# A change to a kernel

A Trainium2 kernel in Tile. Each change is traced through the code before it is run; then its result is given, and at the end why.

## The inputs

From the reference program:

~~~python
D_MODEL = 1024
BATCH = 1
SEQ = 1024
DEPTH = 2
DEC_BATCH = 8
DEC_SEQ = 4
PAST_LEN = 1024
PAGE_SIZE = 128
N_MIXERS = 2
N_SWA = (DEPTH + 1) // 2
N_GDN = DEPTH // 2
SWA_HEADS = 16
SWA_KV_HEADS = 4
SWA_HEAD_DIM = 64
SWA_GROUP = SWA_HEADS // SWA_KV_HEADS
WINDOW = 128
SWA_BLOCK = WINDOW
SWA_Q_W = SWA_HEADS * SWA_HEAD_DIM
SWA_KV_W = SWA_KV_HEADS * SWA_HEAD_DIM
SWA_IN_W = 2 * SWA_Q_W + 2 * SWA_KV_W
SWA_SCALE = SWA_HEAD_DIM ** -0.5
GDN_QK_HEADS = 8
GDN_V_HEADS = 16
GDN_HEAD_DIM = 128
GDN_K_W = GDN_QK_HEADS * GDN_HEAD_DIM
GDN_V_W = GDN_V_HEADS * GDN_HEAD_DIM
GDN_CONV = 4
GDN_CONV_CH = 2 * GDN_K_W + GDN_V_W
GDN_IN_W = GDN_CONV_CH + GDN_V_W + 2 * GDN_V_HEADS
GDN_CHUNK = 64
EPS = 1e-6
kernel_name = 'hybrid_swa_sink_gdn_adaln_step'
_drawn_inputs = setup_inputs
def setup_inputs(seed: int = 0) -> dict:
    key = jax.random.key(seed)
    ks = jax.random.split(key, 24)
    f32 = jnp.float32
    def nrm(k, shape, s):
        return s * jax.random.normal(k, shape, f32)
    w_buf = min(WINDOW, PAST_LEN)
    dt = jnp.exp(jax.random.uniform(ks[17], (N_GDN, GDN_V_HEADS), f32, math.log(1e-3), math.log(1e-1)))
    return {
        'x_prompt': nrm(ks[0], (BATCH, SEQ, D_MODEL), 1.0),
        'x_sample': nrm(ks[1], (DEC_BATCH, DEC_SEQ, D_MODEL), 1.0),
        'cache_swa_k': nrm(ks[2], (N_SWA, DEC_BATCH, w_buf, SWA_KV_HEADS, SWA_HEAD_DIM), 1.0),
        'cache_swa_v': nrm(ks[3], (N_SWA, DEC_BATCH, w_buf, SWA_KV_HEADS, SWA_HEAD_DIM), 1.0),
        'state_gdn_conv': nrm(ks[4], (N_GDN, DEC_BATCH, GDN_CONV - 1, GDN_CONV_CH), 1.0),
        'state_gdn_s': nrm(ks[5], (N_GDN, DEC_BATCH, GDN_V_HEADS, GDN_HEAD_DIM, GDN_HEAD_DIM), 0.1),
        'c_prompt': nrm(ks[6], (BATCH, D_MODEL), 1.0),
        'c_sample': nrm(ks[7], (DEC_BATCH, D_MODEL), 1.0),
        'norm_g': 1.0 + nrm(ks[8], (DEPTH, D_MODEL), 0.02),
        'w_mod': nrm(ks[9], (DEPTH, D_MODEL, 3 * D_MODEL), 0.5 * D_MODEL ** -0.5),
        'b_mod': nrm(ks[10], (DEPTH, 3 * D_MODEL), 0.01),
        'swa_w_in': nrm(ks[11], (N_SWA, D_MODEL, SWA_IN_W), D_MODEL ** -0.5),
        'swa_sinks': nrm(ks[12], (N_SWA, SWA_HEADS), 0.5),
        'swa_w_out': nrm(ks[13], (N_SWA, SWA_Q_W, D_MODEL), SWA_Q_W ** -0.5),
        'gdn_w_in': nrm(ks[14], (N_GDN, D_MODEL, GDN_IN_W), D_MODEL ** -0.5),
        'gdn_conv_w': nrm(ks[15], (N_GDN, GDN_CONV, GDN_CONV_CH), GDN_CONV ** -0.5),
        'gdn_a_log': jnp.log(jax.random.uniform(ks[16], (N_GDN, GDN_V_HEADS), f32, 1.0, 16.0)),
        'gdn_dt_bias': dt + jnp.log(-jnp.expm1(-dt)),
        'gdn_o_norm_g': 1.0 + nrm(ks[18], (N_GDN, GDN_HEAD_DIM), 0.02),
        'gdn_w_out': nrm(ks[19], (N_GDN, GDN_V_W, D_MODEL), GDN_V_W ** -0.5),
        'final_norm_g': 1.0 + nrm(ks[20], (D_MODEL,), 0.02),
    }
def setup_inputs(seed=0):
    import zlib
    import numpy as np
    out = dict(_drawn_inputs(seed))
    spreads = {}
    factors = {'b_mod': 2.754, 'swa_sinks': 8.0, 'gdn_o_norm_g': 8.0, 'final_norm_g': 2.947}
    for name, (base, spread) in spreads.items():
        noise = np.random.default_rng([zlib.crc32(name.encode()), seed]).standard_normal(out[name].shape)
        drawn = base * np.exp(spread * noise) if base else spread * noise
        out[name] = __import__('jax').numpy.asarray(drawn.astype(out[name].dtype))
    for name, factor in factors.items():
        out[name] = (out[name] * factor).astype(out[name].dtype)
    return out
~~~

## The kernel

This version passes the check below. Parts that the changes do not touch are left out, as marked.

~~~python
import numpy as np
import concourse.bass as bass
import concourse.tile as tile
from concourse import mybir
F32 = mybir.dt.float32
F32R = mybir.dt.float32r
I32 = mybir.dt.int32
AF = mybir.ActivationFunctionType
ALU = mybir.AluOpType
AX = mybir.AxisListType
PSUM = bass.MemoryType.PSUM
DRAM = bass.MemoryType.DRAM
P = 128
D = 1024
KD = D // P
TP = 1024
NB = TP // P
DB = 8
DS = 4
TS = DB * DS
T = TP + TS
GRP = [(0, 384), (384, 768), (768, 1056)]
GW = 384
NEG = -1.0e30
EPS = 1e-6
HQ = 8
HV = 16
# ... lines 28 to 70 left out
        self.core, self.name, self.engine = core, name, getattr(core.nc, name)
# ... lines 72 to 148 left out
    def __init__(self, core, pool, bufs=1, since=0.0):
        self.core, self.pool, self.bufs, self.since = core, pool, bufs, since
    def tile(self, shape, dt, tag=None, name=None, bufs=None):
        bufs = bufs or self.bufs
        if tag is None:
            t = self.pool.tile(shape, dt, name=name)
        else:
            t = self.core.slot((id(self.pool), tag), bufs, self.pool.tile(shape, dt, tag=tag, name=name, bufs=bufs))
        self.core.used.setdefault(t.tensor.name, (self.since, "pool"))
        return t
# ... lines 159 to 179 left out
def body(tc, I, O, cst_ap, dbg=None):
# ... lines 181 to 188 left out
    dr = es.enter_context(tc.tile_pool(name="dr", bufs=1, space=DRAM))
# ... lines 190 to 196 left out
    ZB, VB, SB = 1, 3, 4
# ... lines 198 to 224 left out
    zo = [zp.tile([P, 4, T], F32, tag=f"zo{i}", name="zo") for i in range(2)]
# ... lines 226 to 304 left out
    def modulation_put(l, js, mT):
        w = 64 * len(js)
        mv = mT[:, 0:4 * w].rearrange("p (c r) -> p c r", r=w)
        for q, j in enumerate(js):
            bs = bT[:, 24 * l + 4 * j:24 * l + 4 * j + 4]
            bc = bT[:, 24 * l + 8 + 4 * j:24 * l + 12 + 4 * j]
            nc.vector.tensor_tensor(Sh[l][:, 4 * j:4 * j + 4, :], mv[:, :, 32 * q:32 * q + 9],
                                    bs.unsqueeze(2).to_broadcast([P, 4, 9]), ALU.add)
# ... lines 313 to 400 left out
    def weave(gen, name, hq=None):
# ... lines 402 to 482 left out
        w_raw.tiles = raws
# ... lines 484 to 502 left out
    hhi = hp.tile([P, KD, T], F32R, tag="hhi", name="hhi")
    hlo = hp.tile([P, KD, T], F32R, tag="hlo", name="hlo")
# ... lines 505 to 525 left out
    def turn_x(ts, dgs, after):
        for q, t in enumerate(ts):
            parts = P if t < NB else TS
            for kk in range(2):
                pt = psb(("pj3", "lg", "pj3", "lg", "pj3", "ob")[(2 * t + kk) % 6])
                for j in range(4):
                    k = kk * 4 + j
# ... lines 533 to 535 left out
                dst = zo[kk][:, :, t * P:t * P + parts]
                if kk == 0:
# ... lines 538 to 543 left out
    def shape_h(i):
        k0 = 4 * i
        for k in range(k0, k0 + 4):
            fu = xp.tile([P, TP], F32, tag="fu", name="fu", bufs=FB)
            sc, sh = Sc[0][:, k, 0:1], Sh[0][:, k, 0:1]
            for c0, c1 in ((0, 512), (512, TP)) if k == k0 else ((0, TP),):
                cs = slice(c0, c1)
                if k % 2 == 0:
                    nc.vector.tensor_scalar(fu[:, cs], zo[i][:, k - k0, cs], sc, sh, ALU.mult, ALU.add)
                else:
                    nc.scalar.activation(fu[:, cs], zo[i][:, k - k0, cs], AF.Identity, bias=sh, scale=sc)
                last = nc.scalar.copy(hhi[:, k, cs], fu[:, cs])
                (nc.vector if k % 2 == 0 else nc.gpsimd).tensor_sub(hlo[:, k, cs], fu[:, cs], f(hhi[:, k, cs]))
            if k == k0:
                ks, bc = slice(k0, k0 + 4), [P, 4, DB, DS]
                fs = xp.tile([P, 4, TS], F32, tag="fs", name="fs")
                f4 = fs.rearrange("p k (b t) -> p k b t", t=DS)
                nc.gpsimd.tensor_tensor(f4, zo[i][:, :, TP:T].rearrange("p k (b t) -> p k b t", t=DS),
                                        Sc[0][:, ks, 1:9].unsqueeze(3).to_broadcast(bc), ALU.mult)
                nc.gpsimd.tensor_tensor(f4, f4, Sh[0][:, ks, 1:9].unsqueeze(3).to_broadcast(bc), ALU.add)
                nc.gpsimd.tensor_copy(hhi[:, ks, TP:T], fs)
                nc.gpsimd.tensor_sub(hlo[:, ks, TP:T], fs, f(hhi[:, ks, TP:T]))
# ... lines 566 to 570 left out
    def first_half(i, p_, kks):
# ... lines 572 to 574 left out
        for kk in kks:
            k = 4 * i + kk
            for gi, (a, b) in enumerate(GRP):
                for n, (x, y) in enumerate(((hi, hhi), (hi, hlo), (lo, hhi))):
                    mm = nc.tensor.matmul(fps[p_][gi], x[:, kk, :], y[:, k, a:b], start=(k == 0 and n == 0),
# ... lines 580 to 623 left out
    if dbg is not None and "hT" in dbg:
        with tc.tile_pool(name="dbgp", bufs=1, side="right") as dp:
            hh = dp.tile([P, KD, T], F32, name="hh")
# ... lines 627 to 631 left out
    at = at_guard.__enter__()
    if True:
# ... lines 634 to 650 left out
        def keys_out(pr, ktk, kst):
            cs = slice(pr * P, (pr + 1) * P)
            nc.sync.dma_start(O["new_k_p"][0, 0].rearrange("s h d -> s (h d)")[:, cs], ktk)
            for b in range(DB):
                t_ = later(1)
                yield t_
                nc.sync.dma_start(nks[b, P - DS:P, cs], kst[b * DS:(b + 1) * DS, :])
# ... lines 658 to 666 left out
        def kproj(pr):
            khh, kll = ([at.tile([P, T], F32R, tag=f"{nm}{a}", name=nm) for a in range(2 * (1 - pr))] for nm in ("khh", "kll"))
# ... lines 669 to 675 left out
            def evac(gi, a0, b0, pj):
                if pr == 1 and gi == 0:
                    until(lambda: begun[0] >= 2 * NB)
                    zo[1] = zp.tile([P, 4, T], F32, tag="zo1", name="zo")
                    nc.parts.add(zo[1].tensor.name)
                    khh.extend(at.tile([P, T], F32R, tag=f"khh{a}", name=f"khh{a}") for a in range(2))
                    kll.extend(at.tile([P, T], F32R, tag=f"kll{a}", name=f"kll{a}") for a in range(2))
                for a in range(2):
                    own = slice(64 * a, 64 * a + 64)
                    oth = slice(64 - 64 * a, 128 - 64 * a)
                    src = pj[own]
                    nc.scalar.copy(khh[a][own, a0:b0], src)
                    nc.scalar.copy(khh[a][oth, a0:b0], src)
                    nc.vector.tensor_sub(kll[a][own, a0:b0], src, f(khh[a][own, a0:b0]))
                    nc.vector.tensor_sub(kll[a][oth, a0:b0], src, f(khh[a][own, a0:b0]))
                if gi == 2:
                    nc.scalar.copy(kx, pj[:, 896 - a0:1056 - a0])
                    for a in range(2):
                        nc.scalar.copy(kxs[:, 2 * pr + a, :], pj[64 * a:64 * a + 64, 1024 - a0:1056 - a0])
# ... lines 695 to 726 left out
        def qproj(pr, g):
            qs = []
            def evac(gi, a0, b0, pj):
                if gi == 0 and pr == 0 and g > 1:
                    if g == 2:
                        spare_.append(zp.tile([P, 4, T], F32R, tag="zo1", name="zq"))
                    qs.extend(spare_[0][:, 2 * (g % 2) + a, :] for a in range(2))
                elif gi == 0:
                    for a in range(2):
# ... lines 736 to 738 left out
                        qs.append(at.tile([P, T], F32R, tag="qs", name="qs", bufs=5))
                for a in range(2):
                    own = slice(64 * a, 64 * a + 64)
                    oth = slice(64 - 64 * a, 128 - 64 * a)
                    nc.scalar.activation(qs[a][own, a0:b0], pj[own], AF.Copy, scale=0.125)
                    nc.vector.scalar_tensor_tensor(qs[a][oth, a0:b0], pj[own], 0.125, f(qs[a][own, a0:b0]),
                                                   ALU.mult, ALU.subtract)
                    if gi == 2:
                        src = pj[own, 1024 - a0:1056 - a0].rearrange("p (b r t) -> p b r t", r=2, t=DS)
# ... lines 748 to 763 left out
        def attend_block(i, n, qs, khh, kll):
# ... lines 765 to 770 left out
            for gg in range(2):
# ... lines 772 to 776 left out
                for a in range(2):
                    o = lg[:, a * 256 + s0:(a + 1) * 256]
                    ks = slice((n - 1) * P + s0, (n + 1) * P)
# ... lines 780 to 838 left out
            ns = slice(n * P, (n + 1) * P)
# ... lines 840 to 854 left out
        def zproj(j):
            def evac(gi, a0, b0, pj):
                th = wb.tile([P, GW], F32, tag="th", name="th", bufs=2)[:, 0:b0 - a0]
                nc.scalar.activation(th, pj, AF.Tanh, scale=0.5)
                e = min(b0, TP)
                m = min(max(P * (attended[0] - NB * (j // 2)), a0), e)
                if m > a0:
                    n = m - a0
                    nc.vector.scalar_tensor_tensor(th[:, 0:n], th[:, 0:n], 1.0, pj[:, 0:n], ALU.add, ALU.mult)
                    zz = zo[j // 4][:, j % 4, a0:m]
                    nc.vector.scalar_tensor_tensor(zz, th[:, 0:n], 0.5, zz, ALU.mult, ALU.mult)
                if m < e:
                    ns = slice(m - a0, e - a0)
                    nc.vector.scalar_tensor_tensor(zo[j // 4][:, j % 4, m:e], th[:, ns], 1.0, pj[:, ns], ALU.add, ALU.mult)
                if gi == 2:
                    ns = slice(TP - a0, T - a0)
                    nc.vector.scalar_tensor_tensor(zss[:, j, :], th[:, ns], 1.0, pj[:, ns], ALU.add, ALU.mult)
# ... lines 872 to 874 left out
        def cached():
# ... lines 876 to 895 left out
            yield lambda: zcols.get(7, 0) == T
            for pr in range(2):
                for g in range(4):
                    j = pr * 4 + g
                    nc.vector.scalar_tensor_tensor(zo[pr][:, g, TP:T].rearrange("p (b t) -> p b t", t=DS),
# ... lines 901 to 904 left out
        def cached_pair(b2, smk, osv):
# ... lines 906 to 908 left out
            bs = slice(2 * b2, 2 * b2 + 2)
            kc = sa.tile([P, 2, 256], F32, tag="kc", name="kc", bufs=2)
            vc = sa.tile([P, 2, 256], F32, tag="vc", name="vc", bufs=2)
            nc.sync.dma_start(kc, kc_rows[bs].rearrange("b s c -> s b c"))
            nc.sync.dma_start(vc, vc_rows[bs].rearrange("b s c -> s b c"))
# ... lines 914 to 959 left out
            for kv in range(4):
# ... lines 961 to 964 left out
                for r in range(2):
                    r0 = 32 * kv + 16 * r
                    nc.tensor.matmul(o[:, r, :], vc[:, r, kv * 64:(kv + 1) * 64], pT[:, 0, r0:r0 + 16],
# ... lines 968 to 981 left out
        def split_out(i, t):
            parts = P if t < NB else TS
            ohl = split_[i] = []
            yield lambda: zcols.get(7, 0) >= min((t + 1) * P, T)
            if t == NB:
                yield over("cached")
            for kk in range(2):
                yield lambda: pos[0] >= 16 * (i - 1) + 8 + 8 * kk
                ohi = xo.tile([P, 4, P], F32R, tag=f"ohi{kk}", name="ohi")
                olo = xo.tile([P, 4, P], F32R, tag=f"olo{kk}", name="olo") if t < NB else ohi[:, :, TS:2 * TS]
                zv = zo[kk][:, :, t * P:t * P + parts]
# ... lines 993 to 1008 left out
        def load_wo(j0):
# ... lines 1010 to 1025 left out
            while raws_:
                j, hf, raw = raws_.pop(0)
                cs = slice(hf * 512, (hf + 1) * 512)
                hi, lo = whi[j][:, cs], wlo[j][:, cs]
# ... lines 1030 to 1036 left out
        k0 = kproj(0)
# ... lines 1038 to 1105 left out
        sm, wp, wq, wb, at = (Watched(nc, p_, b_) for p_, b_ in ((sm, 2), (wp, 1), (wq, 1), (wb, 1), (at, 1)))
# ... lines 1107 to 1111 left out
        attend(0, q0, *k0)
        weave(cached(), "cached")
        weave(keys0[0], "turning")
        for i, (a, b) in enumerate(ORDER):
# ... lines 1116 to 1121 left out
            for g in range(2, 8, 2):
                if g in qs_ and g + 1 in qs_ and g // 2 not in started and (g < 4 or k1):
                    started.add(g // 2)
                    attend(g // 2, [qs_[g], qs_[g + 1]], *(k1 if g >= 4 else k0))
# ... lines 1126 to 1128 left out
    if True:
        x1d = dr.tile([T, D], F32, name="x1d")
# ... lines 1131 to 1151 left out
        def add_out(pj, i, t, hf):
            parts = P if t < NB else TS
            ns = slice(hf * 512, (hf + 1) * 512)
# ... lines 1155 to 1188 left out
        def shape(i, t, xt, ss, parts):
# ... lines 1190 to 1198 left out
            for kk in range(2):
                yield ready(dg, xt)
                pt = yield from bank("lg")
                for q in range(4):
                    nc.tensor.matmul(pt[:, q * parts:(q + 1) * parts], xt[:, (4 * kk + q) * P:(4 * kk + q + 1) * P], dg,
# ... lines 1204 to 1206 left out
                for q in range(4):
                    k = 4 * kk + q
                    if t < NB and kk == 0:
# ... lines 1210 to 1222 left out
                hi, lo = (h[t // 3][:, 4 * kk:4 * kk + 4, c0:c0 + parts] for h in (h2hi, h2lo))
# ... lines 1224 to 1230 left out
        def first_weights():
# ... lines 1232 to 1234 left out
            kwr.extend(load_raw([(0, HQ * P, P)], gin[:, 4 * q:4 * q + 4, :], P) for q in range(2))
# ... lines 1236 to 1245 left out
        for i, t in enumerate(turned_):
# ... lines 1247 to 1252 left out
            order = [(kk, hf) for kk in range(2) for hf in range(2)]
            for kk, hf in order if i < NB else sorted(order, key=lambda o: o[::-1]):
                if True:
                    ns = slice(hf * 512, (hf + 1) * 512)
# ... lines 1257 to 1263 left out
                    for k in range(4 * kk, 4 * kk + 4):
                        until(lambda: len(split_.get(i, ())) > kk and (k, hf) in placed)
                        ohl = split_[i][kk]
# ... lines 1267 to 1274 left out
                    if kk == 1:
                        weave(add_out(pj, i, t, hf), "add")
            if i == NB - 1:
                weave(first_weights(), "ahead")
        until(over("ahead"))
        xo_guard.__exit__(None, None, None)
        for g in reversed(wo_guards):
            g.__exit__(None, None, None)
    zp_guard.__exit__(None, None, None)
    gk_guard = tc.tile_pool(name="gk", bufs=1, side="right")
    gk = gk_guard.__enter__()
    sm_first, sm_guard = sm, tc.tile_pool(name="small2", bufs=2, side="right")
    sm = Watched(nc, sm_guard.__enter__(), 2)
    sconv = I["state_gdn_conv"][0].rearrange("b t c -> (b t) c")
    gcr = dr.tile([HV * NB, P], F32, name="gcr")
    gbr = dr.tile([2, HV, TS], F32, name="gbr")
    zd = dr.tile([HV * P, TP], F32, name="zd")
    gTd = dr.tile([HV * P, TP], F32, name="gTd")
    smd = dr.tile([48, P, TS], F32, name="smd")
    ong = gk.tile([P, 1], F32, name="ong")
    nc.sync.dma_start(ong, I["gdn_o_norm_g"].rearrange("o d -> d o"))
    beta = gk.tile([P, HV, NB], F32, name="beta")
    gc = gk.tile([P, HV, NB], F32, name="gc")
    Eg = gk.tile([P, HV, NB], F32, name="Eg")
    nEg = gk.tile([P, HV, NB], F32, name="nEg")
    Kd = gk.tile([P, HV, NB], F32, name="Kd")
    Gt = gk.tile([P, HV, NB], F32, name="Gt")
    gct = gk.tile([P, P], F32, name="gct")
    gbs = gk.tile([P, 2, HV], F32, name="gbs")
    gbT = gk.tile([2 * HV, TS], F32, name="gbT")
    gs, Xd, gs_guard = None, [], None
    def decays():
        nonlocal gs, gs_guard
        ab_guard = tc.tile_pool(name="ab", bufs=1, side="right")
        ab = Watched(nc, ab_guard.__enter__(), since=nc.free["tensor"])
        abT = ab.tile([64, T], F32, name="abT")
# ... lines 1311 to 1315 left out
        al = ab.tile([P, HV], F32, name="al")
        nc.sync.dma_start(al, I["gdn_a_log"].partition_broadcast(P))
        dtb = ab.tile([P, HV], F32, name="dtb")
# ... lines 1319 to 1350 left out
        def t3(nm):
            return ab.tile([P, HV, NC], F32, name=nm)
        x = t3("x")
        nc.vector.tensor_tensor(x, AB[:, :, 0:HV].rearrange("p c h -> p h c"),
                                dtb.unsqueeze(2).to_broadcast([P, HV, NC]), ALU.add)
        bt = t3("bt")
        nc.scalar.activation(bt, AB[:, :, HV:32].rearrange("p c h -> p h c"), AF.Exp, scale=-1.0)
# ... lines 1358 to 1377 left out
        nc.vector.scalar_tensor_tensor(g, x, -1.0, al.unsqueeze(2).to_broadcast([P, HV, NC]), ALU.mult, ALU.mult)
        gp_ = ab.tile([P, HV, NB], F32, name="gpr")
# ... lines 1380 to 1421 left out
        nc.tensor.transpose(pt[0:2 * HV, 0:P], gbs.rearrange("p i h -> p (i h)"), ident)
        yield soon(pt)
        nc.scalar.copy(gbT, pt[0:2 * HV, 0:TS])
# ... lines 1425 to 1430 left out
    for r in range(HQ):
        pz, pv = [4096 + 2 * r * P, 4096 + (2 * r + 1) * P], [2 * HQ * P + 2 * r * P, 2 * HQ * P + (2 * r + 1) * P]
        pk = [(HQ + r + 1) * P]
        plan += [r * P] + (pz + (pv + pk if r in VK else pk + pv) if r + 1 < HQ else pv + pz)
# ... lines 1435 to 1438 left out
    if True:
# ... lines 1440 to 1444 left out
        XRs, convs = [gj.tile([P, 3 + T], F32, name=f"XR{i}") for i in range(2)], []
# ... lines 1446 to 1448 left out
        def conv(ct, sm0, dst, done, run=None):
            cs = slice(ct * P, (ct + 1) * P)
            n_, XR = len(convs), XRs[len(convs) % 2]
            convs.append(0)
            def evac(gi, a0, b0, pj):
                e = min(b0, TP)
                until(lambda: (n_ < 2 or convs[n_ - 2] == 4) and open_["vT"] < VB and (gi < 2 or open_["st"] == 0))
                nc.scalar.copy(XR[:, 3 + a0:3 + b0], pj)
                u = dst(gi, a0, b0)
                up = u[:, 0:e - a0]
                nc.scalar.activation(up, XR[:, a0:e], AF.Copy, scale=cw[:, 0, ct:ct + 1])
                def taps():
                    for i in range(1, 4):
                        yield idle("vector", up, XR[:, a0:])
                        nc.vector.scalar_tensor_tensor(up, XR[:, a0 + i:e + i], cw[:, i, ct:ct + 1], up, ALU.mult, ALU.add)
# ... lines 1464 to 1466 left out
                    done(gi, a0, min(b0, TP), up)
                weave(taps(), "taps")
                if gi == 2:
                    st = gj.tile([24, P], F32, tag="st", name="st")
                    nc.sync.dma_start(st, sconv[:, cs])
                    open_["st"] += 1
                    def samples():
                        yield ready(st, XR[:, TP:])
# ... lines 1475 to 1477 left out
                        nc.tensor.transpose(pt[0:35, P:2 * P], XR[:, TP:TP + 35], ident)
# ... lines 1479 to 1483 left out
                        nc.gpsimd.tensor_copy(XS[:, :, 3:7], XR[:, 3 + TP:3 + T].rearrange("p (b t) -> p b t", t=DS))
                        nc.sync.dma_start(ncp[:, cs], cvo[0:3])
                        for t in range(1, DS):
                            nc.sync.dma_start(ncs[t - 1, :, cs], cvo[3 + t:35:DS])
                        uf = gj.tile([P, TS], F32, tag="us", name="us", bufs=2)
                        us = uf.rearrange("p (b t) -> p b t", t=DS)
                        nc.gpsimd.tensor_scalar_mul(us, XS[:, :, 0:DS], cw[:, 0, ct:ct + 1])
                        for i in range(1, 4):
                            yield idle("gpsimd")
                            tp = gj.tile([P, DB, DS], F32, tag="tp", name="tp", bufs=2)
                            nc.gpsimd.tensor_scalar_mul(tp, XS[:, :, i:i + DS], cw[:, i, ct:ct + 1])
                            nc.gpsimd.tensor_tensor(us, us, tp, ALU.add)
                        yield soon(uf)
                        nc.scalar.activation(uf, uf, AF.Silu)
                        nc.sync.dma_start(smd[sm0], uf)
                        convs[n_] += 1
                        open_["st"] -= 1
                    weave(samples(), "samples")
            (run or projected)(evac)
        def proj_kq(hq, st, which=(0, 1), run=None):
            for nm, ct, s0 in [(("kT", HQ + hq, HQ), ("qT", hq, 0))[w] for w in which]:
                full = gp.tile([P, T], F32, tag=nm, name=nm, bufs=2)
                st[nm] = full
                conv(ct, s0 + hq, lambda gi, a0, b0, full=full: full[:, a0:b0],
                     lambda gi, *a, nm=nm: st.update({nm + "done": gi == 2}), run)
            return st
        def proj_v(hq, st):
            vo = st["vo"] = [half(hq).tile([P, 2, 2, P], F32, tag="vo", name="vo", bufs=4) for _ in range(4)]
            for h in range(2):
                def done(gi, a0, b0, u, h=h):
                    n = (b0 - a0) // P
                    def turn():
# ... lines 1516 to 1521 left out
                        for c in range(n):
                            cc = a0 // P + c
# ... lines 1524 to 1527 left out
                        st["turned"] = st.get("turned", 0) + 1
                    weave(turn(), "turn")
                def place(gi, a0, b0):
                    open_["vT"] += 1
                    return gj.tile([P, GW], F32, tag="vT", name="vT", bufs=VB)[:, 0:b0 - a0]
                conv(2 * HQ + 2 * hq + h, 2 * HQ + 2 * hq + h, place, done)
        zs = {}
        def proj_z(j):
            def evac(gi, a0, b0, pj):
                th = gj.tile([P, GW], F32, tag="th", name="th", bufs=2)[:, 0:b0 - a0]
                nc.scalar.activation(th, pj, AF.Silu)
                e = min(b0, TP)
                nc.sync.dma_start(zd[j * P:(j + 1) * P, a0:e], th[:, 0:e - a0])
                zs[j] = b0
                if gi == 2:
                    nc.sync.dma_start(smd[32 + j], th[:, TP - a0:T - a0])
                if j == HV - 1:
                    k0, nk = 3 * gi, min(3, HK - 3 * gi)
                    place_out(k0, *[hp.tile([P, nk, D], F32R, tag=f"{nm}{gi}", name=nm) for nm in ("h2hi", "h2lo")])
            if j == HV - 1:
                until(over("ahead"))
                weave(load_out(0, 3, 6, HK), "load")
            projected(evac)
        def half(hq):
            return gp if hq % 2 else gs
        finished, solved, gated, inverted = [-1], [0], [0], [0]
        def decay_blocks(hq, st):
            yield lambda: gs is not None and finished[0] >= hq - 2
            DP = st["DP"] = []
            for cp_ in range(4):
                dt_ = half(hq).tile([P, 2, 2, P], F32, tag="DP", name="DP", bufs=4)
                DP.append(dt_)
                for h in range(2):
                    r0 = (2 * hq + h) * NB + 2 * cp_
                    nc.sync.dma_start(dt_[:, h], gcr[r0:r0 + 2, :].partition_broadcast(P))
            for cp_ in range(4):
                dt_ = DP[cp_]
                for h in range(2):
                    for cc in range(2):
                        yield idle("vector", dt_)
                        nc.vector.scalar_tensor_tensor(dt_[:, h, cc, :], dt_[:, h, cc, :],
                                                       gc[:, 2 * hq + h, 2 * cp_ + cc:2 * cp_ + cc + 1], C["mku"],
# ... lines 1570 to 1576 left out
        def turn_sum(src, ss, s0, lg, ktok=None):
            for hf in range(2):
# ... lines 1579 to 1588 left out
                if ktok is not None:
                    for c2 in range(2):
# ... lines 1591 to 1593 left out
                        nc.scalar.copy(kt.rearrange("p c d -> p (c d)"), pt[:, c2 * 256:c2 * 256 + 256])
                give(lg, pt)
        def solve(hq, st):
# ... lines 1597 to 1599 left out
            hs = slice(2 * hq, 2 * hq + 2)
# ... lines 1601 to 1616 left out
            Ld = dr.tile([64, 32, 32], F32, name="Ld", tag="Ld", bufs=2)
            Xdd = dr.tile([64, 32, 32], F32, name="Xdd", tag="Xdd", bufs=2)
            UZ = st["UZ"] = []
            yield lambda: "decay" in st
            for c4 in range(2):
                pk = yield from bank(lg)
                for c in range(4):
                    cs = slice((4 * c4 + c) * P, (4 * c4 + c + 1) * P)
                    nc.tensor.matmul(pk[:, c * P:(c + 1) * P], kT[:, cs], kT[:, cs], start=True, stop=True)
                for c2 in range(2):
                    cp_ = 2 * c4 + c2
                    ut = half(hq).tile([P, 2, 2, P], F32, tag="UZ", name="UZ", bufs=4)
                    UZ.append(ut)
                    for cc in range(2):
                        c = 2 * cp_ + cc
                        for h in range(2):
                            yield idle("vector", pk, st["DP"][cp_])
                            nc.vector.scalar_tensor_tensor(ut[:, h, cc, :], pk[:, (c % 4) * P:(c % 4 + 1) * P],
                                                           sj[:, h, c:c + 1], st["DP"][cp_][:, h, cc, :], ALU.mult, ALU.mult)
                    uv = ut.rearrange("p h c i -> p (h c) i")
                    for b in range(4):
                        bs = slice(32 * b, 32 * b + 32)
                        p0 = b * 16 + cp_ * 4
                        nc.sync.dma_start(Ld[p0:p0 + 4].rearrange("q j i -> j q i"), uv[bs, :, bs])
# ... lines 1641 to 1643 left out
        def invert(hq, st, Ld, Xdd):
# ... lines 1645 to 1651 left out
            for cp_ in range(4):
                uv = UZ[cp_].rearrange("p h c i -> p (h c) i")
                for b in range(4):
                    bs = slice(32 * b, 32 * b + 32)
                    nc.gpsimd.memset(uv[bs, :, bs], 0.0)
# ... lines 1657 to 1669 left out
                nc.sync.dma_start(Xc[32 * b:32 * b + 32], Xdd[16 * b:16 * b + 16].rearrange("q i c -> i q c"))
            Ms, uzs = [], [t_.rearrange("p h c i -> p (h c) i") for t_ in UZ]
            def diagonal():
                for cp_, uz in enumerate(uzs):
                    xd = Xd[cp_ % 2]
                    yield soon(Xc)
                    for b in range(4):
                        bs = slice(32 * b, 32 * b + 32)
                        nc.gpsimd.tensor_tensor(xd[bs, :, bs], Xc[bs, 4 * cp_:4 * cp_ + 4, :],
                                                C["lo32"][bs, :].unsqueeze(1).to_broadcast([32, 4, 32]), ALU.mult)
                    yield lambda: st.get("pairs", 0) >= cp_ - 2
                    yield ready(xd)
                    pm = yield from bank(lg)
                    pmv = pm.rearrange("p (q i) -> p q i", q=4)
                    for q in range(4):
                        nc.tensor.matmul(pmv[:, q, 0:96], uz[:, q, :], xd[:, q, 0:96], start=True, stop=True)
                    yield soon(pm)
                    M = gs.tile([P, 4, 96], F32, tag="M", name="M", bufs=3)
                    nc.scalar.activation(M, pmv[:, :, 0:96], AF.Copy, scale=-1.0)
                    give(lg, pm)
                    nc.vector.transpose(uz.rearrange("p q i -> p (q i)"), xd.rearrange("p q i -> p (q i)"))
                    Ms.append(M)
            def blocks():
                for v in range(6):
                    parts = [(v - s, 64 - 32 * s) for s in range(3) if 0 <= v - s < 4]
                    yield lambda: len(Ms) > parts[0][0]
                    yield ready(*[Ms[cp_] for cp_, _ in parts], *[UZ[cp_] for cp_, _ in parts])
                    pz = yield from bank(lg)
                    pzv = pz.rearrange("p (q i) -> p q i", q=4)
                    for q in range(4):
                        for cp_, r0 in reversed(parts):
                            rs, cs = slice(r0, r0 + 32), slice(r0 + 32, P)
                            nc.tensor.matmul(pzv[rs, q, cs], Ms[cp_][:, q, rs], uzs[cp_][:, q, cs], start=True, stop=True,
                                             skip_group_check=True)
                    yield soon(pz)
                    for cp_, r0 in reversed(parts):
                        rs, cs = slice(r0, r0 + 32), slice(r0 + 32, P)
                        nc.vector.tensor_copy(uzs[cp_][rs, :, cs], pzv[rs, :, cs])
# ... lines 1708 to 1713 left out
        def decayed(hq, st):
# ... lines 1715 to 1721 left out
            for c4 in range(2):
                pk = yield from bank("lg")
                for c in range(4):
                    cs = slice((4 * c4 + c) * P, (4 * c4 + c + 1) * P)
                    nc.tensor.matmul(pk[:, c * P:(c + 1) * P], kT[:, cs], qT[:, cs], start=True, stop=True)
# ... lines 1727 to 1734 left out
        def chain(hq, st):
# ... lines 1736 to 1738 left out
            S = gp.tile([P, 2, P], F32, tag="S", name="S", bufs=2)
            def gating(cp_):
                vt = vo[cp_]
                yield lambda: gated[0] == 4 * hq + cp_ and zs.get(2 * hq + 1, 0) >= 256 * (cp_ + 1)
# ... lines 1743 to 1745 left out
                for h in range(2):
                    for c2 in range(2):
                        nc.scalar.activation(jk, vt[:, h, c2, :], AF.Square, accum_out=mo[:, h, c2:c2 + 1])
                zl = gp.tile([P, 2, 2 * P], F32, tag="zl", name="zl", bufs=ZB)
                rs_ = slice(2 * hq * P, (2 * hq + 2) * P)
                ts_ = slice(cp_ * 256, (cp_ + 1) * 256)
                nc.sync.dma_start(zl, zd[rs_, ts_].rearrange("(h p) i -> p h i", p=P))
                yield idle("vector", mo)
                nc.vector.scalar_tensor_tensor(mo, mo, 1.0 / P,
                                               epq[:, 2 * cp_:2 * cp_ + 2].unsqueeze(1).to_broadcast([P, 2, 2]),
# ... lines 1756 to 1758 left out
                for h in range(2):
                    for c2 in range(2):
                        yield idle("scalar", fo)
                        q = h * 2 + c2
                        nc.scalar.activation(vt[:, h, c2, :], vt[:, h, c2, :], AF.Copy, scale=fo[:, q:q + 1])
                yield ready(vt)
                pt = yield from bank("tr")
                for h in range(2):
                    for c2 in range(2):
                        q = h * 2 + c2
                        nc.tensor.transpose(pt[:, q * P:(q + 1) * P], vt[:, h, c2, :], ident)
                zf = zl.rearrange("p h i -> p (h i)")
                yield idle("vector", pt, zl)
                nc.vector.scalar_tensor_tensor(zf, pt, ong, zf, ALU.mult, ALU.mult)
                give("tr", pt)
                nc.sync.dma_start(gTd[rs_, ts_].rearrange("(h p) i -> p h i", p=P), zl)
                gated[0] += 1
            given = [0]
            def output(c, S, uo):
                cp_, cc = c // 2, c % 2
                vt = vo[cp_]
                yield ready(S, uo)
                pb = psb("mi")
                if c > 0:
                    nc.tensor.matmul(pb[:, 0:256], qT[:, c * P:(c + 1) * P], S.rearrange("p h d -> p (h d)"),
                                     start=True, stop=True)
                for h in range(2):
                    nc.tensor.matmul(pb[:, 256 + h * P:256 + (h + 1) * P], DP[cp_][:, h, cc, :], uo[:, h, :], start=True, stop=True)
                yield soon(pb)
                if c > 0:
# ... lines 1789 to 1799 left out
                if cc == 1:
                    weave(gating(cp_), "gating")
            for c in range(NB):
                cp_, cc = c // 2, c % 2
                vt = vo[cp_]
# ... lines 1805 to 1815 left out
                for h in range(2):
                    nc.tensor.matmul(py[:, h * P:(h + 1) * P], UZ[cp_][:, h, cc, :], vt[:, h, cc, :], start=True, stop=True)
# ... lines 1818 to 1826 left out
                nc.tensor.matmul(pa[:, 256:512], ktok[cp_][:, cc, :], us.rearrange("p h d -> p (h d)"), start=True, stop=True)
# ... lines 1828 to 1830 left out
                    Sn = gp.tile([P, 2, P], F32, tag="S", name="S", bufs=2)
# ... lines 1832 to 1841 left out
        HK = HV // 2
        loaded, whs, wls = set(), [None] * HV, [None] * HV
        def place_out(k0, wh_, wl_):
            nc.parts |= {wh_.tensor.name, wl_.tensor.name}
            for q in range(wh_.shape[1]):
                whs[k0 + q], wls[k0 + q] = wh_[:, q, :], wl_[:, q, :]
        def load_out(*cuts):
            pieces = [(hf, k) for k0, k1 in zip(cuts, cuts[1:]) for hf in range(2) for k in range(k0, k1)]
            raws_ = []
            def fetch():
                if pieces:
                    hf, k = pieces.pop(0)
                    ns = slice(hf * 512, (hf + 1) * 512)
# ... lines 1855 to 1887 left out
        for r in range(HQ):
# ... lines 1889 to 1893 left out
            if r + 1 < HQ:
# ... lines 1895 to 1912 left out
        until(lambda: gated[0] >= 4 * (HQ - 1))
# ... lines 1914 to 1918 left out
        x2d = dr.tile([T, D], F32, name="x2d")
        nc.parts |= {x2d.tensor.name, gTd.tensor.name}
        gate = x3.tile([P, D], F32, name="gp", tag="gp")
        pos, prepared, stored, opened, gathered, outs = [0], {}, [0], [], [-1], [0]
        def prepare(b, part, t):
            cs = slice(t * P, (t + 1) * P)
            ohl = prepared[b] = []
            if t == NB:
                yield over("core")
            for kk in range(2):
                if t == NB:
                    yield lambda: pos[0] >= 16 * (b - 1) + 8 + 8 * kk
                    gh = x3.tile([P, 4, P], F32R, tag="ohi", name="ohi", bufs=2)
                    g4 = gsT[:, HK * part + 4 * kk:HK * part + 4 * kk + 4]
                    yield idle("scalar", g4)
                    nc.scalar.copy(gh[:, :, 0:TS], g4)
                    yield idle("vector", gh)
                    nc.vector.tensor_sub(gh[:, :, TS:2 * TS], g4, f(gh[:, :, 0:TS]))
                    ohl.append((gh,))
                    continue
                yield lambda: b == 0 or len(prepared[b - 1]) > kk
                r0 = (part * HK + 4 * kk) * P
                of = x3.tile([P, 4, P], F32, tag="of", name="of", bufs=2)
                nc.sync.dma_start(of, gTd[r0:r0 + 512, cs].rearrange("(k p) t -> p k t", p=P))
                yield lambda: pos[0] >= 16 * (b - 1) + 8 + 8 * kk
                ohi = x3.tile([P, 4, P], F32R, tag="ohi", name="ohi", bufs=2)
                olo = x3.tile([P, 4, P], F32R, tag="olo", name="olo", bufs=2)
                yield idle("scalar", of)
                nc.scalar.copy(ohi, of)
                eng = "gpsimd" if kk else "vector"
                yield idle(eng, ohi)
                getattr(nc, eng).tensor_sub(olo, of, f(ohi))
                ohl.append((ohi, olo))
        xts_ = {}
        def rows_of(b, part, t):
            yield lambda: stored[0] >= b - 1
            cs = slice(t * P, min((t + 1) * P, T))
            xt = xts_[b] = x3.tile([P, D], F32, tag="xt", name="xt", bufs=2)
            nc.sync.dma_start(xt[0:cs.stop - cs.start], (x2d if part else x1d)[cs])
# ... lines 1958 to 1963 left out
        def finish(b, xt, rows, dst, last):
            if last:
# ... lines 1966 to 1972 left out
                for hf in range(2):
                    ns = slice(hf * 512, (hf + 1) * 512)
# ... lines 1975 to 1986 left out
        sums = []
        def gather(pj, n, part, t, hf):
            ns = slice(hf * 512, (hf + 1) * 512)
# ... lines 1990 to 1998 left out
            if part:
# ... lines 2000 to 2003 left out
            if hf == 1:
                weave(finish(n // 2, xt, P, (O["y_p"][0] if part else x2d)[t * P:(t + 1) * P], part), "finish")
        blocks_ = [(0, t) for t in range(NB + 1)] + [(1, t) for t in list(range(NB - 1)) + [NB, NB - 1]]
        LB = len(blocks_) - 1
        def gather_samples(pj, n, part, hf):
            ns = slice(hf * 512, (hf + 1) * 512)
# ... lines 2010 to 2020 left out
            if part:
                yield from squares(xt, TS, hf)
            gathered[0] += 1
            if hf == 1:
                weave(finish(n // 2, xt, TS, O["y_s"].rearrange("b t d -> (b t) d") if part else x2d[TP:T], part), "finish")
        def out_block(b):
            part, t = blocks_[b]
# ... lines 2028 to 2032 left out
            for k0, k1 in ((0, 4), (4, HK)):
                for hf in range(2):
# ... lines 2035 to 2040 left out
                    pj, ns = pjs[hf], slice(hf * 512, (hf + 1) * 512)
                    for k in range(k0, k1):
                        kw_ = part * HK + k
# ... lines 2044 to 2048 left out
                        for n, (x, y) in enumerate(pairs):
                            x = x[:, k % 4, 0:P if t < NB else 2 * TS]
                            nc.tensor.matmul(pj[0:x.shape[1]], x, y, start=(k + n == 0), stop=(k == HK - 1 and n == len(pairs) - 1))
                            stages()
                        pos[0] += 1
                    if k1 == HK:
                        weave(gather_samples(pj, 2 * b + hf, part, hf) if t == NB else
                              gather(pj, 2 * b + hf, part, t, hf), "gather")
                if b == NB and k0 == 0:
# ... lines 2058 to 2065 left out
        S1 = O["new_s_s"][0].rearrange("b h k d -> b k h d")
        def flat(t_):
            return t_.rearrange("p t d -> p (t d)")
        sp2 = es.enter_context(tc.tile_pool(name="sp2", bufs=1, side="left"))
        K96 = sp2.tile([96, HQ * P], F32R, name="K96")
        U96 = sp2.tile([96, HV * P], F32R, name="U96")
        gsT = sp2.tile([P, HV, TS], F32, name="gsT")
        kq_guard = tc.tile_pool(name="kq", bufs=1, side="left")
        kqs = kq_guard.__enter__().tile([P, 2, 512], F32, name="kqs")
        sg_guard = tc.tile_pool(name="sg", bufs=1, side="left")
        sg = Watched(nc, sg_guard.__enter__())
        def states_times():
            zq = sg.tile([P, DB, HQ, 32], F32, name="zq")
            qk = sg.tile([P, 4, P], F32, tag="S0", name="qk", bufs=SB).rearrange(
                "p a (c t) -> p (a c) t", t=TS).rearrange("p (i h) t -> p h i t", i=2)
            nc.sync.dma_start(qk.rearrange("p h i t -> p i h t"), smd[0:2 * HQ].rearrange("(i h) p t -> p i h t", i=2))
            us_ = [(g * 4 + b, hd, jj) for g in range(2) for hd in range(2) for b in range(4) for jj in range(2)]
            sts = []
            def fetch():
                if len(sts) < len(us_):
                    b, hd, jj = us_[len(sts)]
                    st = sg.tile([P, 4, P], F32, tag="S0", name="S0", bufs=SB)
                    nc.sync.dma_start(st, S0[b][:, 8 * hd + 4 * jj:8 * hd + 4 * jj + 4])
                    sts.append(st)
            for b in range(DB):
                yield idle("gpsimd")
                nc.gpsimd.memset(zq[:, b], 0.0)
            for b in range(DB):
                c0 = 8 * (b % 4)
                yield idle("vector", qk)
                nc.vector.tensor_copy(zq[:, b, :, c0:c0 + 8].rearrange("p h (i t) -> p h i t", i=2),
                                      qk[:, :, :, b * DS:(b + 1) * DS])
# ... lines 2098 to 2115 left out
    def halves(dst, pt, cs, order):
        for q, lo_ in enumerate(order):
            d = dst[32 * q:32 * q + 32, cs]
            if lo_:
                nc.vector.tensor_sub(d, pt[0:TS], f(dst[0:TS, cs]))
# ... lines 2121 to 2123 left out
    def core():
# ... lines 2125 to 2130 left out
        out_banks = ("pj", "pj", "tr", "ob")
        sl_guard = tc.tile_pool(name="sl", bufs=1, side="right")
        sl = Watched(nc, sl_guard.__enter__(), since=nc.free["tensor"] + SL)
        def t2(nm, dt=F32):
            return sl.tile([P, DS, P], dt, tag="t2", name=nm, bufs=4)
        def turned(dst, srcs, parts=P):
            yield ready(*srcs)
            pt = yield from bank("lg")
            for q, src in enumerate(srcs):
                nc.tensor.transpose(pt[0:parts, q * P:(q + 1) * P], src, ident)
            yield soon(pt)
            dst(pt)
            give("lg", pt)
        qk = flat(t2("qk2")).rearrange("p (i h t) -> p i h t", i=2, h=HQ)
        nc.sync.dma_start(qk.rearrange("p i h t -> p (i h) t"), smd[0:2 * HQ].rearrange("n p t -> p n t"))
        vs = t2("vs")
        vsm = flat(vs).rearrange("p (n t) -> p n t", t=DS)
        nc.sync.dma_start(flat(vs).rearrange("p (n t) -> p n t", t=TS), smd[2 * HQ:2 * HQ + HV].rearrange("n p t -> p n t"))
        gH = sl.tile([P, DS], F32, name="gH")
        bH = sl.tile([P, DS], F32, name="bH")
        nc.sync.dma_start(gH, gbr[0].rearrange("h (b t) -> (h b) t", t=DS))
        nc.sync.dma_start(bH, gbr[1].rearrange("h (b t) -> (h b) t", t=DS))
        for h4 in range(2):
            yield from turned(lambda pt: halves(K96, pt, slice(h4 * 512, (h4 + 1) * 512), (0, 0, 1)),
                              [qk[:, 1, h4 * 4 + q, :] for q in range(4)], TS)
        def by_head(nm, srcs):
            dst = sl.tile([P, DS, P], F32, name=nm)
            yield from turned(lambda pt: nc.scalar.copy(flat(dst), pt), srcs)
            return dst
        VH = yield from by_head("VH", [vsm[:, :, t] for t in range(DS)])
        QKH = []
        for i in range(2):
            qd = t2("qd")
            qv = qd.rearrange("p t (h r b) -> p t h r b", r=2, b=DB)
            src = qk[:, i].rearrange("p h (b t) -> p t h b", t=DS)
            for t in range(DS):
                yield idle("vector")
                nc.vector.tensor_copy(qv[:, t], src[:, t].unsqueeze(2).to_broadcast([P, HQ, 2, DB]))
# ... lines 2169 to 2221 left out
        KQT = sl.tile([P, HV * DB, 2, DS], F32, name="KQT")
# ... lines 2223 to 2257 left out
        uT = flat(t2("uT")).rearrange("p (h r) -> p h r", r=TS)
# ... lines 2259 to 2261 left out
        for h4 in range(4):
            yield from turned(lambda pt: halves(U96, pt, slice(h4 * 512, (h4 + 1) * 512), (0, 1, 0)),
# ... lines 2264 to 2277 left out
        yield idle("vector")
        nc.vector.tensor_reduce(mo, pr_, AX.X, ALU.add)
        nc.vector.tensor_scalar(mo, mo, 1.0 / P, EPS, ALU.mult, ALU.add)
        fo = s4("foH")
        yield idle("vector")
        rsqrt(nc, sm, fo, mo, 4, tag="foH_")
        yield idle("vector")
        nc.vector.tensor_tensor(oH, oH, fo.unsqueeze(2).to_broadcast([P, DS, P]), ALU.mult)
        yield from turned(lambda pt: nc.scalar.activation(gsT.rearrange("p h (b t) -> p t h b", t=DS),
                                                          pt.rearrange("p (t h b) -> p t h b", t=DS, b=DB),
                                                          AF.Copy, scale=ong2),
                          [oH[:, t, :] for t in range(DS)])
        zsm = t2("zsm")
        zsv = flat(zsm).rearrange("p (n t) -> p n t", t=TS)
        nc.sync.dma_start(zsv, smd[32:48].rearrange("n p t -> p n t"))
        yield idle("vector", zsm, gsT)
        nc.vector.tensor_tensor(gsT, gsT, zsv, ALU.mult)
    def second_half():
        nonlocal gate_s, wo2_guard
        yield over("states")
        sg_guard.__exit__(None, None, None)
        wo2_guard = tc.tile_pool(name="wo2", bufs=1, side="left")
        wo2 = wo2_guard.__enter__()
        place_out(8, *[wo2.tile([P, 5, D], F32R, name=n) for n in ("whB0", "wlB0")])
        gate_s = wo2.tile([TS, D], F32, name="gate_s")
        weave(gate_rows(gate_s, "sels"), "prepare")
        weave(load_out(8, 13, HV), "load")
    wide = []
    def new_states():
# ... lines 2307 to 2310 left out
        units, at = [], [0]
        def fetch():
            b, h0 = at[0] // HV, at[0] % HV
# ... lines 2314 to 2377 left out
    arrays, I, O = {}, {}, {}
# ... lines 2379 to 2381 left out
        I[name] = nc.dram_tensor("in_" + name, a.shape, mybir.dt.from_np(a.dtype), kind="ExternalInput").ap()
# ... lines 2383 to 2390 left out
~~~

## The check

Each version is built for the chip and then run in the instruction-level simulator with its race detector on. The run must end, and the outputs must be finite and agree with the reference within bounds. A version can fail by a data race, a semaphore race, a deadlock, NaN or inf, wrong values, a read of memory that it has not written, or a refusal by the build. The simulator fills memory that was never written with NaN and refuses most reads of bytes that still belong to an earlier tile. Tile gives a tile its slot at its first write; tiles of one tag take their slots in the order in which the code first writes them, while other ready work may be reordered; a deadlock over slots is found when the kernel is built.

## Change 1, to the kernel above

~~~diff
--- before.py
+++ after.py
@@ -1682,7 +1682,9 @@
                     pm = yield from bank(lg)
                     pmv = pm.rearrange("p (q i) -> p q i", q=4)
                     for q in range(4):
-                        nc.tensor.matmul(pmv[:, q, 0:96], uz[:, q, :], xd[:, q, 0:96], start=True, stop=True)
+                        for b in range(3):
+                            bs = slice(32 * b, 32 * b + 32)
+                            nc.tensor.matmul(pmv[:, q, bs], uz[bs, q, :], xd[bs, q, bs], start=True, stop=True)
                     yield soon(pm)
                     M = gs.tile([P, 4, 96], F32, tag="M", name="M", bufs=3)
                     nc.scalar.activation(M, pmv[:, :, 0:96], AF.Copy, scale=-1.0)
~~~

### Trace

1. The diff has one hunk, in `diagonal()` inside `invert`. The single matmul per q, `pmv[:, q, 0:96] = uz[:, q, :].T @ xd[:, q, 0:96]` with K = 128, becomes three matmuls per q with K = 32: `pmv[:, q, bs] = uz[bs, q, :].T @ xd[bs, q, bs]` for b = 0, 1, 2. It touches the PSUM tile `pm` from `bank(lg)`, the `UZ` tiles and `Xd[cp_ % 2]`. No tags, pools or waits change, and no space is added.

2. Shapes and indices. `pmv = pm.rearrange("p (q i) -> p q i", q=4)`. The same `bank` helper gives tiles filled as `pk[:, c * P:(c + 1) * P]` for c = 0..3, so `pm` is 512 fp32 columns, one 2 KiB bank, with i = 128.
- q = 0, b = 0: operands on partitions 0-31, output columns 0-31.
- q = 0, b = 1: partitions 32-63, columns 32-63.
- q = 0, b = 2: partitions 64-95, columns 64-95.
- q = 1, b = 0: partitions 0-31, columns 128-159.
- q = 3, b = 2: partitions 64-95, columns 448-479.
All twelve outputs lie inside the bank and cover exactly `pmv[:, :, 0:96]`, which `nc.scalar.activation(M, pmv[:, :, 0:96], ...)` reads. Nothing unwritten is read from PSUM.

3. Are the operands legal? `uz[bs, q, :]` is [32, 128] and `xd[bs, q, bs]` is [32, 32]. Both are in SBUF and start on the same partition, 0, 32 or 64. The output starts at PSUM partition 0 and spans M = 128 partitions. The Trainium skill, "TensorE: Matmul & The Clock Gate", requires the tile position to match the operand start partitions at multiples of 32, and describes K = 32 slices at `32i` as distinct row groups that run concurrently. These operands fit that form, so each matmul is legal alone.

4. Are the inputs written? `xd[bs, :, bs]` is written for b = 0..3 by `nc.gpsimd.tensor_tensor(xd[bs, :, bs], Xc[...], C["lo32"]...)` just above. The new reads take b = 0..2 of those blocks. `uz[bs, q, :]` is a subset of the old `uz[:, q, :]`, written through `ut[:, h, cc, :]` in `solve` and the `memset(uv[bs, :, bs], 0.0)`. Every new read is inside the old read set.

5. Are the values the same? The old column j in block b was the sum over all 128 partitions of `uz[p, q, m] * xd[p, q, j]`. The new sum keeps only p in `bs`. The printed code writes `xd` only on diagonal blocks, so the dropped terms are zero if the off-diagonal part of `Xd` is zero. The initialisation of `Xd` is left out. On the printed lines there is no sign of a change in value.

6. Do the `start=True` flags spoil each other? Each of the twelve clears the written-bits of the bank on all four quadrants, not the data. Each also has `stop=True` and overwrites its own columns, and no matmul accumulates onto another. Earlier columns keep their data, so this suspicion closes.

7. Can the new neighbours on TensorE be in the bank together? Before the change, the four matmuls into `pm` all used the full 128 rows, one row tile. Now consecutive instructions use row tiles 0, 32, 64, then 0 again for the next q. Each writes all 128 partitions, so all four quadrants of the same bank. The Trainium skill, "PSUM — Partial Sum Buffer", states that different row tiles must not access one bank at the same time, that software has to synchronise them, and that a different address in the same bank and quadrant still collides. Disjoint columns 0-31, 32-63 and 64-95 therefore give no protection. Matmuls start and complete in program order, but row tiles overlap in time, with starts a few nanoseconds apart.

8. Does any line separate them? The inner loop holds the matmul alone, with no yield, drain or wait between b = 0 and b = 1. The columns are disjoint, so no data dependency links them. Tile gives two TensorE instructions on one PSUM tile queue order only, which does not cover row tiles sharing a bank. The contrast in `blocks()` is exact: `pzv[rs, q, cs]` with `Ms[cp_][:, q, rs]` keeps all rows and writes different quadrants, which is column tiling and is allowed. The conflict stands from the first pair, hq = 0, cp_ = 0, q = 0, b = 0 against b = 1.

9. Remaining places. The reader `M` follows `yield soon(pm)` and depends on all writes of `pm`. `give(lg, pm)` and `nc.vector.transpose` into `uz` are unchanged and still follow the matmul reads. No tag, pool or wait in the code changes, so no deadlock is expected.

10. Weighing. Shapes, written bytes, values and written-bits all close. One fault remains and is present on every schedule: unsynchronised writes from different row tiles into one PSUM bank and quadrant. The forecast is a PSUM bank conflict, reported as a data race at the first `diagonal()` call. A refusal by the build is possible but rests on no printed line.

Verdict before the run: it fails with a data race (chance of passing: 17 in 100).

### Result

The version failed with a data race.

~~~text
PsumBankConflict: PSUM bank conflict (core 0): PE WRITE(ps_mi_7878) and the earlier PE WRITE(ps_mi_7878) both use PSUM bank 6, partitions 0-31, and nothing orders them: the earlier instruction is PE instruction #3794 and engine PE is only synchronized with PE instructions through #3764. PSUM collision: two Tensor Engine matmuls from different row tiles (stationary operands at SBUF partitions 0 and 32, tiling mode 32x128) write the same PSUM bank quadrant (partitions 0-127 and 0-127) without ordering. The PE array runs different row tiles of one tiling mode concurrently; on trn2 this is NRT error 1004 (PSUM_COLLISION) at 4 or more fp32 columns per matmul and silently wrong sums at 1-2 columns.
Prior Instruction I-7879 :  PE Matmult wait:S[Pool_49]>=181 out=[dt.float32@ps_mi_7878_set:[[512, 128], [1, 32]]] in=[dt.float32@Xd0_6530_set:[[512, 32], [1, 32]], dt.float32@UZ_6730_set:[[512, 32], [1, 128]]] start_tensor_calc=True stop_tensor_calc=True tile_size=(32, 128) tile_position=(0, 0) 
Current Instruction I-7880 :  PE Matmult wait:S[Pool_49]>=182 out=[dt.float32@ps_mi_7878_set+32:[[512, 128], [1, 32]]] in=[dt.float32@Xd0_6530_set+16416:[[512, 32], [1, 32]], dt.float32@UZ_6730_set+16384:[[512, 32], [1, 128]]] start_tensor_calc=True stop_tensor_calc=True tile_size=(32, 128) tile_position=(32, 0) 
~~~

## Why change 1 failed

Another version passed the same check. Against the failing version (the hunks that bear on the fault; 8 others are left out):

~~~diff
--- before.py
+++ after.py
@@ -1682,9 +1682,7 @@
                     pm = yield from bank(lg)
                     pmv = pm.rearrange("p (q i) -> p q i", q=4)
                     for q in range(4):
-                        for b in range(3):
-                            bs = slice(32 * b, 32 * b + 32)
-                            nc.tensor.matmul(pmv[:, q, bs], uz[bs, q, :], xd[bs, q, bs], start=True, stop=True)
+                        nc.tensor.matmul(pmv[:, q, 0:96], uz[:, q, :], xd[:, q, 0:96], start=True, stop=True)
                     yield soon(pm)
                     M = gs.tile([P, 4, 96], F32, tag="M", name="M", bufs=3)
                     nc.scalar.activation(M, pmv[:, :, 0:96], AF.Copy, scale=-1.0)
~~~

The split in `diagonal()` turns one K = 128 matmul into `nc.tensor.matmul(pmv[:, q, bs], uz[bs, q, :], xd[bs, q, bs], ...)`. Blocks b = 0, 1, 2 start their operands at SBUF partitions 0, 32, 64, which are three row tiles, and each writes all 128 partitions of the one bank of `pm`.

The message names I-7879 at `tile_position=(0, 0)` and I-7880 at `(32, 0)`. The offsets 16384 = 32 × 512 and 16416 = 32 × 512 + 32 make them q = 0, b = 0 and b = 1, columns 0-31 and 32-63 of bank 6. I-7880 waits only on `S[Pool_49]>=182`, likely the GpSimd write of its `xd` block. TensorE is synchronised with itself through #3764, and the earlier matmul is #3794.

The rule stands in the message and in the Trainium skill, "PSUM — Partial Sum Buffer": different row tiles may not use one bank at the same time, and software must order them. That page reports error 1004 from 4 fp32 columns per matmul; these write 32, so a chip is harmed whenever they overlap (not run).

The passing version restores `uz[:, q, :], xd[:, q, 0:96]`. All four matmuls then use the full 128 rows, no second row tile exists, and the fault is cured, not silenced.

The trace in hindsight. Step 7 decided the case, row tiles 0, 32, 64 writing the same quadrants of one bank, and step 8 found no line ordering them. The message confirms q = 0, b = 0 against b = 1; `Xd0` shows an even `cp_`, so hq = 0, cp_ = 0 is likely but not named. Step 2 inferred 512 columns from another use of `bank`; `[[512, 128], [1, 32]]` confirms it. Step 8 describes the source: the built I-7880 does carry a Pool wait, which orders nothing on TensorE. The build refusal left open in step 10 did not occur. Step 5 rested on the left-out initialisation of `Xd` and stays open, since the run stopped before any comparison.

To carry over. When a K = 128 matmul is split into K = 32 pieces whose operands start at different partitions, check whether the pieces write the same PSUM bank and quadrant. Disjoint columns and TensorE queue order do not separate row tiles.
